# A change to a kernel

A Trainium2 kernel in Tile. Each change is traced through the code before it is run; then its result is given, and at the end why.

## The inputs

From the reference program:

~~~python
D_MODEL = 1024
BATCH = 1
SEQ = 512
DEPTH = 1
GRID_W = 64
CTX_LEN = 256
EPS = 1e-6
MLA_HEADS = 8
MLA_NOPE = 64
MLA_ROPE = 32
MLA_V_HEAD = 64
MLA_Q_LORA = 384
MLA_KV_LORA = 256
MLA_WIDTH = MLA_HEADS * MLA_V_HEAD
MLA_SCALE = (MLA_NOPE + MLA_ROPE) ** -0.5
ROPE_AXIS_DIM = MLA_ROPE // 2
ROPE_THETA = 10000.0
Q_BLOCK = 128
GLA_HEADS = 4
GLA_HEAD_K = 128
GLA_HEAD_V = 128
GLA_KEY = GLA_HEADS * GLA_HEAD_K
GLA_VALUE = GLA_HEADS * GLA_HEAD_V
GLA_QSCALE = GLA_HEAD_K ** -0.5
GATE_RANK = 16
GATE_NORM = 16.0
GLA_CHUNK = 64
D_FF = 2816
CONV_W = 3
IN_SPLITS = (MLA_Q_LORA, MLA_KV_LORA, MLA_ROPE, GLA_KEY, GLA_KEY, GLA_VALUE, GLA_VALUE, 2 * GATE_RANK, 2 * D_MODEL)
IN_COLS = sum(IN_SPLITS)
kernel_name = "hybrid_mla_gla_convglu_dit"
_drawn_inputs = setup_inputs
def setup_inputs(seed: int = 0) -> dict:
    key = jax.random.key(seed)
    ks = jax.random.split(key, 24)
    f32 = jnp.float32
    def normal(k, shape, s=1.0):
        return s * jax.random.normal(k, shape, f32)
    def dense(k, shape, fan_in, gain=1.0):
        return normal(k, shape, gain * fan_in ** -0.5)
    def norm_gain(k, shape):
        return 1.0 + normal(k, shape, 0.05)
    return {
        "x": normal(ks[0], (BATCH, SEQ, D_MODEL)),
        "c": normal(ks[1], (BATCH, D_MODEL)),
        "ctx": normal(ks[2], (BATCH, CTX_LEN, D_MODEL)),
        "c_ctx": normal(ks[3], (D_MODEL,)),
        "w_ada": dense(ks[4], (DEPTH, D_MODEL, 6 * D_MODEL), D_MODEL, 0.5),
        "b_ada": normal(ks[5], (DEPTH, 6 * D_MODEL), 0.01),
        "norm1_g": norm_gain(ks[6], (DEPTH, D_MODEL)),
        "w_in": dense(ks[7], (DEPTH, D_MODEL, IN_COLS), D_MODEL),
        "q_norm_g": norm_gain(ks[8], (DEPTH, MLA_Q_LORA)),
        "w_uq": dense(ks[9], (DEPTH, MLA_Q_LORA, MLA_HEADS * (MLA_NOPE + MLA_ROPE)), MLA_Q_LORA),
        "kv_norm_g": norm_gain(ks[10], (DEPTH, MLA_KV_LORA)),
        "w_ukv": dense(ks[11], (DEPTH, MLA_KV_LORA, MLA_HEADS * (MLA_NOPE + MLA_V_HEAD)), MLA_KV_LORA),
        "gla_w_decay": dense(ks[12], (DEPTH, 2, GATE_RANK, GLA_KEY), GATE_RANK),
        "gla_b_decay": normal(ks[13], (DEPTH, 2, GLA_KEY), 0.1),
        "gla_norm_g": norm_gain(ks[14], (DEPTH, GLA_HEAD_V)),
        "w_br_mla": dense(ks[15], (DEPTH, MLA_WIDTH, D_MODEL), MLA_WIDTH),
        "w_br_gla": dense(ks[16], (DEPTH, GLA_VALUE, D_MODEL), GLA_VALUE),
        "w_out": dense(ks[17], (DEPTH, D_MODEL, D_MODEL), D_MODEL),
        "norm2_g": norm_gain(ks[18], (DEPTH, D_MODEL)),
        "w_up": dense(ks[19], (DEPTH, D_MODEL, 2 * D_FF), D_MODEL),
        "conv_w": dense(ks[20], (DEPTH, CONV_W, CONV_W, D_FF), CONV_W * CONV_W),
        "conv_b": normal(ks[21], (DEPTH, D_FF), 0.01),
        "w_down": dense(ks[22], (DEPTH, D_FF, D_MODEL), D_FF),
        "final_g": norm_gain(ks[23], (D_MODEL,)),
    }
def setup_inputs(seed=0):
    import zlib
    import numpy as np
    out = dict(_drawn_inputs(seed))
    spreads = {}
    factors = {'ctx': 3.775,
     'c_ctx': 3.183,
     'b_ada': 5.415,
     'norm1_g': 4.866,
     'q_norm_g': 8.0,
     'w_uq': 4.111,
     'kv_norm_g': 8.0,
     'gla_w_decay': 3.211,
     'gla_b_decay': 8.0,
     'gla_norm_g': 8.0,
     'norm2_g': 3.533,
     'conv_b': 43.178}
    for name, (base, spread) in spreads.items():
        noise = np.random.default_rng([zlib.crc32(name.encode()), seed]).standard_normal(out[name].shape)
        drawn = base * np.exp(spread * noise) if base else spread * noise
        out[name] = jnp.asarray(drawn.astype(out[name].dtype))
    for name, factor in factors.items():
        out[name] = (out[name] * factor).astype(out[name].dtype)
    return out
~~~

## The kernel

This version passes the check below. Parts that the changes do not touch are left out, as marked.

~~~python
from contextlib import ExitStack
import numpy as np
import concourse.bass as bass
import concourse.tile as tile
from concourse import mybir
from concourse._compat import with_exitstack
F32 = mybir.dt.float32
F32R = mybir.dt.float32r
I32 = mybir.dt.int32
AF = mybir.ActivationFunctionType
ALU = mybir.AluOpType
AX = mybir.AxisListType
T = 512
C = 256
D = 1024
KT = 8
NH = 8
GH = 4
FF = 2816
NF = FF // 128
EPS = 1e-6
ATT_SCALE = 96.0 ** -0.5
GQ_SCALE = 128.0 ** -0.5
CQ, CKV, CKR, CGQ, CGK, CGV, CGR, CLOW, CGA, CGB = (
    0, 384, 640, 672, 1184, 1696, 2208, 2720, 2752, 3776)
ROWS = [("c", 8), ("c_ctx", 8), ("norm1_g", 8), ("b_ada", 48), ("q_norm_g", 3), ("kv_norm_g", 2),
# ... lines 27 to 32 left out
NROWS = _r
NROW1 = ROW0["q_norm_g"]
def _constants():
    k = {}
    i = np.arange(128)
    ident = np.eye(128, dtype=np.float32)
    twice_diag = np.ones((128, 128), np.float32) + ident
    below = ((i[:, None] % 64) < i[None, :64]).astype(np.float32)
    sel = np.zeros((128, 2), np.float32)
# ... lines 42 to 58 left out
NCONST = 128 * 2 + 64 + 2
@with_exitstack
def block_kernel(ctx: ExitStack, tc: tile.TileContext, p, out):
    nc = tc.nc
    V, A, G, PE, SY = nc.vector, nc.scalar, nc.gpsimd, nc.tensor, nc.sync
    cnt = [0]
    def tl(pool, shape, dt, tag, bufs=None):
        cnt[0] += 1
        kw = {} if bufs is None else {"bufs": bufs}
        return pool.tile(shape, dt, name=f"{tag}_{cnt[0]}", tag=tag, **kw)
    cpool = ctx.enter_context(tc.tile_pool(name="cpool", bufs=1))
    small = ctx.enter_context(tc.tile_pool(name="small", bufs=2))
    s4 = ctx.enter_context(tc.tile_pool(name="s4", bufs=30))
    st = ctx.enter_context(tc.tile_pool(name="st", bufs=4))
    psp = ctx.enter_context(tc.tile_pool(name="psp", bufs=4, space=bass.MemoryType.PSUM))
    A.preload_act_table_set("natural_log_exp_and_others")
    def pb():
        return tl(psp, [128, 512], F32, "pb", 4)
    def p2():
        return tl(psp, [128, 1024], F32, "p2", 2)
    def S4(shape, dt=F32R):
        return tl(s4, shape, dt, "s4")
    def S4f():
        return S4([128, 1024], F32)
    def sm(n, tag, bufs=2):
        return tl(small, [128, n], F32, tag, bufs)
    def raw_tile():
        return tl(st, [128, 1024], F32, "raw", 3)
    def whl():
        return tl(st, [128, 1024], F32R, "whi", 4), tl(st, [128, 1024], F32R, "wlo", 4)
    def f(ap):
        return ap.bitcast(F32)
    def tt(eng, out_, a, b, op):
        return eng.tensor_tensor(out=out_, in0=a, in1=b, op=op)
    def sub(eng, out_, a, b):
        eng.tensor_tensor(out=out_, in0=a, in1=b, op=ALU.subtract)
    def split(hi, lo, src, eng=None):
        A.copy(hi, src)
        sub(eng or G, lo, src, f(hi))
    def mm3(o, sh, sl, mh, ml, first, last):
        PE.matmul(o, lhsT=sh, rhs=mh, start=first, stop=False)
        PE.matmul(o, lhsT=sh, rhs=ml, start=False, stop=False)
        PE.matmul(o, lhsT=sl, rhs=mh, start=False, stop=last)
    def mm(o, a, b, first=True, last=True):
        PE.matmul(o, lhsT=a, rhs=b, start=first, stop=last)
    def k3(t_, k, n):
        return t_[:, 0:k * n].rearrange("p (k n) -> p k n", k=k)
    def grp(ap, a):
        return ap.rearrange("p (a b) -> p a b", a=a)
    def rep(ap, a):
        return ap.rearrange("p (a b) -> p a b", a=1).broadcast_to([ap.shape[0], a, ap.shape[1]])
    def each(ap, n):
        return ap.rearrange("p (a b) -> p a b", b=1).broadcast_to([ap.shape[0], ap.shape[1], n])
    def rstd(ss, n, inv_n):
        v, r, t = sm(n, f"rv{n}"), sm(n, f"rr{n}"), sm(n, f"rt{n}")
        V.tensor_scalar(out=v, in0=ss, scalar1=inv_n, scalar2=EPS, op0=ALU.mult, op1=ALU.add)
        V.tensor_scalar(out=r.bitcast(I32), in0=v.bitcast(I32), scalar1=-0.5, scalar2=1597463007.0,
                        op0=ALU.mult, op1=ALU.add)
        V.tensor_scalar(out=v, in0=v, scalar1=-0.5, scalar2=None, op0=ALU.mult)
# ... lines 118 to 123 left out
                tt(V, t, t, v, ALU.mult)
                V.scalar_tensor_tensor(out=r, in0=t, scalar=1.5, in1=r, op0=ALU.add, op1=ALU.mult)
        return r
    def rstd_exp(ss, n, inv_n):
        v, r, t = sm(n, f"rv{n}"), sm(n, f"rr{n}"), sm(n, f"rt{n}")
        V.tensor_scalar(out=v, in0=ss, scalar1=-0.5 * inv_n, scalar2=-0.5 * EPS, op0=ALU.mult, op1=ALU.add)
        A.activation(r, v, AF.Ln, scale=-2.0)
        A.activation(r, r, AF.Exp, scale=-0.5)
        if n == 1:
            V.tensor_scalar(out=t, in0=r, scalar1=r, scalar2=v, op0=ALU.mult, op1=ALU.mult)
            V.tensor_scalar(out=r, in0=t, scalar1=1.5, scalar2=r, op0=ALU.add, op1=ALU.mult)
        else:
            tt(V, t, r, r, ALU.mult)
            tt(V, t, t, v, ALU.mult)
            V.scalar_tensor_tensor(out=r, in0=t, scalar=1.5, in1=r, op0=ALU.add, op1=ALU.mult)
        return r
    def view(name):
        return p[name][0].rearrange("(k p) n -> p k n", p=128)
    w_in, w_ada, w_uq, w_ukv = view("w_in"), view("w_ada"), view("w_uq"), view("w_ukv")
    w_brm, w_brg, w_out, w_up, w_down = (view("w_br_mla"), view("w_br_gla"), view("w_out"), view("w_up"),
                                         view("w_down"))
    def load_cols(w, c0, n=128, k0=0, k1=KT):
        r = raw_tile()
        SY.dma_start(out=k3(r, k1 - k0, n), in_=w[:, k0:k1, c0:c0 + n])
        return r
    def split_w(r, n=1024, eng=None):
        h, l = whl()
        split(h[:, 0:n], l[:, 0:n], r[:, 0:n], eng)
        return h, l
    cst = tl(cpool, [128, NCONST], F32, "cst")
    pcol = tl(cpool, [128, 128], F32, "pcol")
    cwT = tl(cpool, [128, 198], F32, "cwT")
    ident = cst[:, 0:128]
    twice_diag = cst[:, 128:256]
    below = cst[:, 256:320]
    sel = cst[:, 320:322]
    ones = tl(cpool, [128, 128], F32, "ones")
    V.memset(ones, 1.0)
    cstat = tl(cpool, [128, KT, 32], F32, "cstat")
    modsh2 = tl(cpool, [128, 8], F32, "modsh2")
    modsc2 = tl(cpool, [128, 8], F32, "modsc2")
    b1sc = tl(cpool, [128, 8], F32, "b1sc")
    b2sc = tl(cpool, [128, 8], F32, "b2sc")
    def cols(name, j, n):
        return pcol[:, ROW0[name] + j:ROW0[name] + j + n]
    def col(name, j):
        return cols(name, j, 1)
    def mod_part(c0, acc, tile_):
        for k0 in (0, 4):
            r3 = k3(tile_(), 4, 256)
            SY.dma_start(out=r3, in_=w_ada[:, k0:k0 + 4, c0:c0 + 256])
            for k in range(4):
                c_ = cstat[:, k0 + k, 0:1]
                if k0 + k == 0:
                    V.tensor_scalar(out=acc, in0=r3[:, k, :], scalar1=c_, scalar2=None, op0=ALU.mult)
                else:
                    V.scalar_tensor_tensor(out=acc, in0=r3[:, k, :], scalar=c_, in1=acc, op0=ALU.mult, op1=ALU.add)
        return acc
    def mod_small(acc, dst, add_cols, mul_cols):
        ps = pb()
        for i in range(2):
            mm(ps[:, i:i + 1], acc[:, i * 128:(i + 1) * 128], ones[:, 0:1])
        tt(V, dst, ps[:, 0:2], add_cols, ALU.add)
        if mul_cols is not None:
            tt(V, dst, dst, mul_cols, ALU.mult)
    def mod_fin(j, acc):
        j2 = 2 * (j % 4)
        if j < 4:
            mod_small(acc, modsh2[:, j2:j2 + 2], cols("b_ada", 24 + j2, 2), None)
        else:
            mod_small(acc, modsc2[:, j2:j2 + 2], b2sc[:, j2:j2 + 2], cols("norm2_g", j2, 2))
    def mp_tile():
        return sm(256, "mp", 1)
    def mod_norm2(j, tile_):
        return mod_part(3072 + j * 256, mp_tile(), tile_)
    def mod_bcast(acc, dst):
        ps = pb()
        mm(ps[:, 0:256], ones, acc)
        tt(V, dst, dst, ps[:, 0:256], ALU.add)
    hTh = [S4([128, 2, 512]) for _ in range(4)]
    hTl = [S4([128, 2, 512]) for _ in range(4)]
    cTh, cTl = [], []
    def lat(kt, a=0, n=512):
        return hTh[kt // 2][:, kt % 2, a:a + n], hTl[kt // 2][:, kt % 2, a:a + n]
    def cxt(kt, a=0, n=256):
        return cTh[kt // 4][:, kt % 4, a:a + n], cTl[kt // 4][:, kt % 4, a:a + n]
    def tok(kt, t):
        return lat(kt, t * 128, 128) if t < 4 else cxt(kt, (t - 4) * 128, 128)
    def proj(w, ps, tokens=lat, n=512):
        wh, wl = k3(w[0], 8, 128), k3(w[1], 8, 128)
        for k in range(KT):
            h_, l_ = tokens(k)
            mm3(ps[:, 0:n], wh[:, k, :], wl[:, k, :], h_, l_, k == 0, k == 7)
    LF = S4([128, 1024])
    lfs = LF[:, 0:768]
    WD = S4([128, 1024])
    wst, smask = WD[:, 0:512], f(WD)[:, 512:1024]
    oT = [None] * 4
    with tc.tile_pool(name="e1", bufs=1) as e1:
        def EK(n=768, dt=F32):
            return tl(e1, [128, n], dt, "kT", 4)
        def EP():
            return tl(e1, [128, 768], F32, "P", 4)
        qtab = tl(e1, [128, 512], F32, "qtab")
        X0 = tl(e1, [128, 512], F32, "X", 1)
        pk, pk2, pw = X0[:, 0:128], X0[:, 128:256], grp(X0[:, 256:512], 2)
        ktab = tl(e1, [128, 512], F32, "pl", 2)
        V.memset(cstat, 0.0)
        G.memset(f(WD), 0.0)
        def load_rows(eng, name, k):
            src = p[name]
            if name == "c_ctx":
                src = src.rearrange("(a b) -> a b", b=128)
            elif name == "gla_b_decay":
                src = src[0].rearrange("x (a b) -> (x a) b", b=128)
            else:
                src = src.rearrange("x (a b) -> (x a) b", b=128)
            r0 = ROW0[name]
            eng.dma_start(out=pk[r0:r0 + k, :] if r0 < NROW1 else pk2[r0 - NROW1:r0 - NROW1 + k, :], in_=src)
        last = [None]
        def in_turn(out_, in_):
            if last[0] is None:
                last[0] = SY.dma_start(out=out_, in_=in_)
            else:
                with tc.issue_after(last[0].ins):
                    last[0] = SY.dma_start(out=out_, in_=in_)
        def load_ada(j):
            a_, b_ = S4([128, 8, 128], F32), k3(raw_tile(), 8, 128)
            in_turn(a_, w_ada[:, :, j * 128:j * 128 + 128])
            in_turn(b_, w_ada[:, :, 1024 + j * 128:1024 + j * 128 + 128])
            return a_, b_
        kvw = [[S4([128, 4, 256]) for _ in range(2)] for _ in range(2)]
        def load_w(j):
            r = EK()
            in_turn(r[:, 0:640], w_in[:, j, CQ:CQ + 640])
            split(kvw[j // 4][0][:, j % 4, :], kvw[j // 4][1][:, j % 4, :], r[:, 384:640])
            return split_w(r, 384)
        def load_x(t):
            x_t = S4([128, 1024], F32)
            src = p["x"][0, t * 128:(t + 1) * 128, :] if t < 4 else p["ctx"][0, (t - 4) * 128:(t - 3) * 128, :]
            in_turn(x_t, src)
            return x_t
        for i_, (name, k) in enumerate(ROWS):
            load_rows((A if i_ < 4 else G), name, k)
        SY.dma_start(out=cst, in_=p["consts"][:, 0:NCONST])
        xs = [load_x(t) for t in range(2)]
        junk = tl(e1, [128, 1024], mybir.dt.bfloat16, "ph", 2)
        def normalise(t0, n):
            ss = sm(n, f"ssx{n}")
            for t in range(n):
                A.activation(junk, xs[t0 + t], AF.Square, accum_out=ss[:, t:t + 1])
            r_ = rstd_exp(ss, n, 1.0 / D)
            with tc.issue_after(stat.ins):
                for t in range(n):
                    V.tensor_scalar(out=xs[t0 + t], in0=xs[t0 + t], scalar1=r_[:, t:t + 1], scalar2=None, op0=ALU.mult)
        ps0 = pb()
        PE.transpose(ps0[:, 0:16], pk[0:16, :], ident[0:16, 0:16])
        cc = pcol[:, 0:16]
        V.tensor_copy(cc, ps0[:, 0:16])
        se, sc_ = sm(16, "se", 1), sm(16, "sc_", 1)
        A.activation(se, cc, AF.Exp, scale=-1.0)
        V.tensor_scalar(out=se, in0=se, scalar1=1.0, scalar2=None, op0=ALU.add)
        V.reciprocal(sc_, se)
        tt(V, cstat[:, :, 0], cc[:, 0:8], sc_[:, 0:8], ALU.mult)
        stat = tt(V, cstat[:, :, 1], cc[:, 8:16], sc_[:, 8:16], ALU.mult)
        ps0 = pb()
        PE.transpose(ps0[:, 0:NROW1], pk[0:NROW1, :], ident[0:NROW1, 0:NROW1])
        V.tensor_copy(pcol[:, 16:NROW1], ps0[:, 16:NROW1])
        for dst, j in ((b1sc, 8), (b2sc, 32)):
            V.tensor_scalar(out=dst, in0=pcol[:, ROW0["b_ada"] + j:ROW0["b_ada"] + j + 8], scalar1=1.0, scalar2=None,
                            op0=ALU.add)
        shc, scc = tl(small, [128, 8, 2], F32, "shc", 1), tl(small, [128, 8, 2], F32, "scc", 1)
        def modulation(j, ada):
            mp = pb()
            for i in range(2):
                for rnd in range(2):
                    for g in range(4):
                        kt = 2 * g + rnd
                        mm(mp[32 * g:32 * g + 32, 128 * i:128 * i + 128], cstat[:, kt, :], ada[i][:, kt, :], rnd == 0,
                           rnd == 1)
            rows = EP()[:, 0:256]
            V.tensor_copy(rows, mp[:, 0:256])
            mm(mp[:, 256:258], rows[:, 0:128], sel)
            mm(mp[:, 258:260], rows[:, 128:256], sel)
            V.tensor_scalar(out=shc[:, j, :], in0=mp[:, 256:258], scalar1=col("b_ada", j), scalar2=None, op0=ALU.add)
            V.tensor_scalar(out=scc[:, j, :], in0=mp[:, 258:260], scalar1=b1sc[:, j:j + 1], scalar2=col("norm1_g", j),
                            op0=ALU.add, op1=ALU.mult)
        def modulated(j, ctx_, t0=0, n=None):
            n = n or (2 if ctx_ else 4)
            tp = pb()
            for t in range(n):
                PE.transpose(tp[:, t * 128:(t + 1) * 128], xs[4 * ctx_ + t0 + t][:, j * 128:(j + 1) * 128], ident)
            ht = EP()
            A.activation(ht[:, 0:128 * n], tp[:, 0:128 * n], AF.Identity, scale=scc[:, j, ctx_:ctx_ + 1],
                         bias=shc[:, j, ctx_:ctx_ + 1])
            h_, l_ = cxt(j) if ctx_ else lat(j, t0 * 128, n * 128)
            V.tensor_copy(h_, ht[:, 0:128 * n])
            sub(G if ctx_ else V, l_, ht[:, 0:128 * n], f(h_))
        def load_misc():
            r = raw_tile()
            r3 = k3(r, 8, 64)
            SY.dma_start(out=r3[:, :, 0:32], in_=w_in[:, :, CKR:CKR + 32])
            SY.dma_start(out=r3[:, :, 32:64], in_=w_in[:, :, CLOW:CLOW + 32])
            mh, ml_ = S4([128, 8, 128]), S4([128, 8, 128])
            src = k3(raw_tile(), 8, 128)
            V.tensor_copy(src[:, :, 0:32], r3[:, :, 0:32])
            sw_o = src[:, :, 32:64].rearrange("p k (a s d) -> p k a s d", a=2, s=2)
# ... lines 331 to 338 left out
        def decay_weights():
            r = raw_tile()
            for d in range(2):
                SY.dma_start(out=r[64 * d:64 * d + 16, 0:512], in_=p["gla_w_decay"][0, d])
            wd2 = S4([128, 2, 512])
            for d in range(2):
                rw = slice(64 * d, 64 * d + 16)
                split(wd2[rw, 0, :], wd2[rw, 1, :], r[rw, 0:512], V)
            for d in range(2):
                rw = slice(64 * d, 64 * d + 16)
                for n in range(3):
                    SY.dma_start(out=f(wst)[64 * d + 16 * n:64 * d + 16 * n + 16, :], in_=f(wd2)[rw, n % 2, :])
# ... lines 351 to 360 left out
        def kv_w(j, k):
            return [kvw[j // 4][i][:, j % 4, k * 128:(k + 1) * 128] for i in range(2)]
        def latents(j, a, b):
            h_, l_ = lat(j, a, b - a)
            f_, l8 = j == 0 and a == 0, j == 7
            for k in range(2):
                mm3(kb_[k][:, a:b], *kv_w(j, k), h_, l_, f_, l8)
            for k in range(3):
                ws = slice(k * 128, (k + 1) * 128)
                mm3(qb_[k][:, a:b], wj[j][0][:, ws], wj[j][1][:, ws], h_, l_, f_, l8)
# ... lines 371 to 374 left out
        for j in range(8):
# ... lines 376 to 390 left out
            if j == 3:
                normalise(4, 2)
                for _ in range(2):
                    cTh.append(S4([128, 4, 256]))
                    cTl.append(S4([128, 4, 256]))
                decay_weights()
            if j >= 4:
# ... lines 398 to 408 left out
            if j >= 1:
                latents(j, 0, 512)
        def spread(ps, r_, n):
            for t in range(n):
                mm(ps[:, t * 128:(t + 1) * 128], r_[:, t:t + 1].broadcast_to([128, 128]), ident)
        def squares(banks, n):
            sq = [EK() for _ in banks]
            for i, (s_, b_) in enumerate(zip(sq, banks)):
                A.activation(s_[:, 0:128 * n], b_, AF.Square)
                if i:
                    tt(V, sq[0][:, 0:128 * n], sq[0][:, 0:128 * n], s_[:, 0:128 * n], ALU.add)
            return sq[0]
        def factors(sq, n, width):
            ss = pb()
            for t in range(n):
                mm(ss[:, t:t + 1], sq[:, t * 128:(t + 1) * 128], ones[:, 0:1])
            return rstd_exp(ss[:, 0:n], n, 1.0 / width)
        kvLh, kvLl, kvC = S4([128, 2, 512]), S4([128, 2, 512]), S4([128, 4, 256])
        def kvl(k, t=None):
            if t is None:
                return (kvLh[:, k, :], kvLl[:, k, :]), (kvC[:, k, :], kvC[:, 2 + k, :])
            if t < 4:
                return kvLh[:, k, t * 128:(t + 1) * 128], kvLl[:, k, t * 128:(t + 1) * 128]
            a = (t - 4) * 128
            return kvC[:, k, a:a + 128], kvC[:, 2 + k, a:a + 128]
        def kv_norm(banks, rk, n, i):
            rp = pb()
            spread(rp, rk, n)
            rb = EP()
            A.copy(rb[:, 0:128 * n], rp[:, 0:128 * n])
            for k in range(2):
                kn = EP()
                V.scalar_tensor_tensor(out=kn[:, 0:128 * n], in0=banks[k], scalar=col("kv_norm_g", k),
                                       in1=rb[:, 0:128 * n], op0=ALU.mult, op1=ALU.mult)
                split(*kvl(k)[i], kn[:, 0:128 * n], V)
        mps = [None, None]
        def misc(i):
            mps[i] = pb()
            tokens, n = ((lat, 512), (cxt, 256))[i]
            for k in range(KT):
                h_, l_ = tokens(k)
                mm3(mps[i][:, 0:n], mwh[:, k, :], mwl[:, k, :], h_, l_, k == 0, k == 7)
            for d in range(2):
                src = mps[i][64 + 32 * d:96 + 32 * d, 0:n]
                hi = lfs[64 * d:64 * d + 32, 512 * i:512 * i + n]
                A.copy(hi, src)
                sub(V, lfs[64 * d + 32:64 * d + 64, 512 * i:512 * i + n], src, f(hi))
        VV = [S4([128, 1024]) for _ in range(6)]
        wvh, wvl = S4([128, 1024]), S4([128, 1024])
        wkh, wkl = whl()
        for k in range(2):
            r = raw_tile()
            SY.dma_start(out=r, in_=w_ukv[:, k, :])
            r4 = r.rearrange("p (h s d) -> p h s d", h=8, s=2)
            for s, (h_, l_) in ((1, (wvh, wvl)), (0, (wkh, wkl))):
                hv, lv = grp(h_[:, k * 512:(k + 1) * 512], 8), grp(l_[:, k * 512:(k + 1) * 512], 8)
                A.copy(hv, r4[:, :, s, :])
                sub(G, lv, r4[:, :, s, :], f(hv))
        wqh, wql = [], []
        for k in range(3):
            r = raw_tile()
            SY.dma_start(out=r[:, 0:768], in_=w_uq[:, k, :])
            r3 = grp(r[:, 0:768], 8)
            h_, l_ = whl()
            h3, l3 = grp(h_, 8), grp(l_, 8)
            A.copy(h3[:, :, 0:96], r3)
            sub(G, l3[:, :, 0:96], r3, f(h3[:, :, 0:96]))
            for z in (h3, l3):
                src = f(z)[:, :, 64:96].rearrange("p h (a s d) -> p h a s d", a=2, s=2)
                dst = z[:, :, 96:128].rearrange("p h (a s d) -> p h a s d", a=2, s=2)
                for s in range(2):
                    V.tensor_copy(dst[:, :, :, s, :], src[:, :, :, 1 - s, :])
            wqh.append(h3)
            wql.append(l3)
        kps = [None]
        def prep_q(h):
            qp = pb()
            for k in range(3):
                mm3(qp, wqh[k][:, h, :], wql[k][:, h, :], qch[k], qcl[k], k == 0, k == 2)
            X = tl(e1, [128, 512], F32, "X", 1)
            tt(V, X, qp, qtab, ALU.mult)
            q2 = S4([128, 2, 512])
            V.tensor_copy(q2[:, 0, :], X)
            sub(V, q2[:, 1, :], X, f(q2[:, 0, :]))
            return q2
        def prep_k(h):
            i, pr = h % 2, h // 2
            if i == 0:
                kp = p2()
                for (a, b, n) in ((0, 512, 0), (512, 768, 1)):
                    for k in range(2):
                        ws = slice(k * 512 + pr * 128, k * 512 + (pr + 1) * 128)
                        mh, ml = kvl(k)[n]
                        mm3(kp[:, a:b], wkh[:, ws], wkl[:, ws], mh, ml, k == 0, k == 1)
                kps[0] = kp
            A.copy(kTh[i][0:64, :], kps[0][64 * i:64 * i + 64, 0:768])
            sub(V, kTl[i][0:64, :], kps[0][64 * i:64 * i + 64, 0:768], f(kTh[i][0:64, :]))
        def values(t):
            ps = pb()
            for k in range(2):
                sh, sl = kvl(k, t)
                mm3(ps, sh, sl, wvh[:, k * 512:(k + 1) * 512], wvl[:, k * 512:(k + 1) * 512], k == 0, k == 1)
            v4 = VV[t].rearrange("p (r b d) -> p r b d", r=4, b=4)
            p4 = ps.rearrange("p (r i d) -> p r i d", r=4, i=2)
            A.copy(v4[:, :, 0::3, :], p4)
            sub(V, v4[:, :, 1:3, :], p4, f(v4[:, :, 0::3, :]))
# ... lines 515 to 556 left out
        def softmax(h, q2):
            i = h % 2
            P = []
            for n in range(4):
                cs = slice(n * 128, (n + 1) * 128)
                sp = p2()
                for (a, b) in ((0, 512), (512, 768)):
                    mm3(sp[:, a:b], q2[:, 0, cs], q2[:, 1, cs], kTh[i][:, a:b], kTl[i][:, a:b], True, True)
                mx, rs = sm(1, "mx", 4), sm(1, "rs", 4)
                V.tensor_reduce(out=mx, in_=sp[:, 0:768], op=ALU.max, axis=AX.X, negate=True)
                pt = EP()
                A.activation(pt, sp[:, 0:768], AF.Exp, bias=mx, accum_out=rs)
                V.reciprocal(rs, rs)
                G.tensor_scalar(out=pt, in0=pt, scalar1=rs, scalar2=1.0, op0=ALU.mult, op1=ALU.mult)
                P.append(pt)
            return P
        def heads_out(h, po):
            i, pr = h % 2, h // 2
            if i == 0:
                oT[pr] = S4([128, 2, 512])
            rw, ro = slice(64 * i, 64 * i + 64), slice(64 - 64 * i, 128 - 64 * i)
            hi, lo = oT[pr][rw, 0, :], oT[pr][rw, 1, :]
            A.copy(hi, po[rw, :])
            rest = tl(e1, [128, 512], F32, "pl", 2)
            A.copy(rest[rw, :], po[ro, :])
            sub(V, lo, po[rw, :], f(hi))
            tt(G, lo, f(lo), rest[rw, :], ALU.add)
        pend = [None]
        def attend(h, P):
            i, pr = h % 2, h // 2
            po = pb()
            vs = slice(h * 128, (h + 1) * 128)
            for half in range(2):
                for kk in range(3):
                    tp = pb()
                    for m in range(2):
                        for n in range(2):
                            PE.transpose(tp[:, m * 256 + n * 128:m * 256 + (n + 1) * 128],
                                         P[2 * half + n][:, (2 * kk + m) * 128:(2 * kk + m + 1) * 128], ident)
                    ph, pl = tl(e1, [128, 512], F32R, "ph", 2), tl(e1, [128, 512], F32R, "pl", 2)
                    c_ = A.copy(ph, tp)
                    if half == 0 and kk == 1 and pend[0] is not None:
                        with tc.issue_after(c_.ins):
                            heads_out(*pend[0])
                    sub(V, pl, tp, f(ph))
                    for m in range(2):
                        kt = 2 * kk + m
                        for x in (ph, pl):
                            mm(po[:, half * 256:(half + 1) * 256], VV[kt][:, vs], x[:, m * 256:(m + 1) * 256],
                               kt == 0 and x is ph, kt == 5 and x is pl)
                    if (h, half, kk) in between:
                        gla_v(0, between.index((h, half, kk)))
            pend[0] = (h, po)
        glav, wv = [], [None, None]
        between = [(5, 1, 2), (6, 0, 2), (6, 1, 2), (7, 0, 1), (7, 0, 2), (7, 1, 0)]
        def gla_v_weights(half):
            wv[half] = []
            for k0 in (0, 4):
                r = raw_tile()
                SY.dma_start(out=k3(r, 4, 256), in_=w_in[:, k0:k0 + 4, CGV + half * 256:CGV + half * 256 + 256])
                h_, l_ = split_w(r)
                for k in range(4):
                    wv[half].append((k3(h_, 4, 256)[:, k, :], k3(l_, 4, 256)[:, k, :]))
        def gla_v(half, t):
            if half == 0 and t % 2 == 0:
                glav.append(S4([128, 2, 512], F32))
            ps = pb()
            for k in range(KT):
                sh, sl = tok(k, t)
                mm3(ps[:, 0:256], sh, sl, *wv[half][k], k == 0, k == 7)
            A.copy(glav[t // 2][:, t % 2, half * 256:half * 256 + 256], ps[:, 0:256])
        for h in range(NH):
            P = softmax(h, q2s[h])
            if h == 0:
                for t in range(2, 6):
                    values(t)
                q2s.append(prep_q(1))
            if h + 1 < NH:
                prep_k(h + 1)
            if h + 2 < NH:
                q2s.append(prep_q(h + 2))
            if h == 5:
                gla_v_weights(0)
            attend(h, P)
            if h == 6:
                part = mod_norm2(0, raw_tile)
            elif h == 7:
                mod_fin(0, part)
                part = mod_norm2(1, raw_tile)
        heads_out(*pend[0])
        gla_v_weights(1)
        for t in range(6):
            gla_v(1, t)
            if t in (1, 3):
                mod_fin((t + 1) // 2, part)
                part = mod_norm2((t + 3) // 2, raw_tile)
        mod_fin(3, part)
    def sigmoid(dst, ps):
        A.activation(dst, ps, AF.Exp, scale=-1.0)
        A.activation(dst, dst, AF.Ln, bias=1.0)
        A.activation(dst, dst, AF.Exp, scale=-1.0)
    yT = [None] * GH
    m1 = [None] * 4
    gt1 = S4([128, 1024], F32)
    G.dma_start(out=gt1, in_=p["b_ada"][0:1, 2048:3072].broadcast_to([128, 1024]))
    with tc.tile_pool(name="egl", bufs=1) as eg:
        G.memset(smask, 1.0)
        G.memset(grp(smask, 4)[:, :, 0:1], 0.0)
        one_c = ones[:, 0:1].broadcast_to([128, 256])
        def E2(tag, n, bufs):
            return tl(eg, [128, 2, n], F32, tag, bufs)
        def w2():
            return tl(eg, [128, 512], F32, "w2", 2)
        def proj_kq(h):
            wk = split_w(load_cols(w_in, CGK + h * 128))
            kp = p2()
            proj(wk, kp)
            proj(wk, kp[:, 512:768], cxt, 256)
            gk = tl(eg, [128, 768], F32, "gk", 1)
            A.copy(gk, kp[:, 0:768])
            wq = split_w(load_cols(w_in, CGQ + h * 128))
            qp = pb()
            proj(wq, qp)
            gq = tl(eg, [128, 512], F32, "gq", 1)
            A.activation(gq, qp, AF.Copy, scale=GQ_SCALE)
            return gk, gq
        def decay(h):
            zp, zc = p2(), [pb(), pb()]
            T1, T2, C1, C2 = E2("T1", 512, 2), E2("T2", 512, 2), E2("C1", 256, 1), E2("C2", 256, 1)
            for d in range(2):
                rw = slice(64 * d, 64 * d + 64)
                wd = wst[rw, h * 128:(h + 1) * 128]
                mm(zp[:, d * 512:(d + 1) * 512], wd, lfs[rw, 0:512])
                mm(zc[d][:, 0:256], wd, lfs[rw, 512:768])
            z2 = (zp[:, 0:512], zp[:, 512:1024])
            c2 = (zc[0][:, 0:256], zc[1][:, 0:256])
# ... lines 693 to 705 left out
            for d, (mi, la, tot) in enumerate(((63, 127, 255), (64, 0, 0))):
                B4 = grp(T1[:, d, :], 4)
                V.tensor_copy(ml[:, 0, 4 * d:4 * d + 4], B4[:, :, mi])
                V.tensor_copy(ml[:, 1, 4 * d:4 * d + 4], B4[:, :, la])
                sub(V, grp(T2[:, d, :], 4), B4, B4[:, :, mi:mi + 1].broadcast_to([128, 4, 128]))
                V.tensor_scalar(out=C2[:, d, :], in0=C1[:, d, :], scalar1=C1[:, d, tot:tot + 1], scalar2=-1.0,
                                op0=ALU.subtract, op1=ALU.mult)
# ... lines 713 to 718 left out
        def g8(t_):
            return t_.rearrange("p d (a b) -> p (d a) b", a=4)
        def apply(kq, dec):
            gk, gq = kq
            T1, T2, C1, C2, ml = dec
            Qp, Qi = S4([128, 2, 512], F32), S4([128, 2, 512], F32)
            tt(G, C1, rep(gk[:, 512:768], 2), C1, ALU.mult)
            tt(V, Qp, rep(gq, 2), T1, ALU.mult)
            tt(V, T2, rep(gk[:, 0:512], 2), T2, ALU.mult)
            tt(V, g8(T1), g8(T2), each(ml[:, 2, :], 128), ALU.mult)
            tt(V, g8(Qi), g8(Qp), each(ml[:, 0, :], 128), ALU.mult)
            return Qp, Qi
        ORDER = ([0, 1, 2, 3], [3, 2, 1, 0])
        def vh(h, t):
            return glav[t // 2][:, t % 2, h * 128:(h + 1) * 128]
        def to_tokens(dec):
            T1, T2, C1, C2, ml = dec
            tp, tc_ = p2(), pb()
            for d in range(2):
                for t in range(2):
                    PE.transpose(tc_[:, d * 256 + t * 128:d * 256 + (t + 1) * 128], C1[:, d, t * 128:(t + 1) * 128], ident)
            V.tensor_copy(C2, grp(tc_, 2))
            for d in range(2):
                for t in ORDER[d][:3]:
                    PE.transpose(tp[:, d * 512 + t * 128:d * 512 + (t + 1) * 128], T1[:, d, t * 128:(t + 1) * 128], ident)
            A.copy(T1[:, 0, 0:384], tp[:, 0:384])
            A.copy(T1[:, 1, 128:512], tp[:, 640:1024])
        def states(h, dec):
            T1, T2, C1, C2, ml = dec
            up = p2()
            St = tl(eg, [128, 2, 4, 128], F32, "S", 1)
            for d in range(2):
                for t in range(2):
                    mm(up[:, d * 512:d * 512 + 128], C2[:, d, t * 128:(t + 1) * 128], vh(h, 4 + t), t == 0, t == 1)
                for n in range(3):
                    t = ORDER[d][n]
                    mm(up[:, d * 512 + (n + 1) * 128:d * 512 + (n + 2) * 128], T1[:, d, t * 128:(t + 1) * 128], vh(h, t))
            for d in range(2):
                A.copy(St[:, d, ORDER[d][0], :], up[:, d * 512:d * 512 + 128])
            for n in range(3):
                for d in range(2):
                    t, t_ = ORDER[d][n], ORDER[d][n + 1]
                    V.scalar_tensor_tensor(out=St[:, d, t_, :], in0=St[:, d, t, :], scalar=ml[:, 1, 4 * d + t:4 * d + t + 1],
                                           in1=up[:, d * 512 + (n + 1) * 128:d * 512 + (n + 2) * 128],
                                           op0=ALU.mult, op1=ALU.add)
            return St
        def output(h, dec, Q, St):
            K = dec[1]
# ... lines 767 to 769 left out
            for t in range(4):
                c0, c1 = slice(t * 128, t * 128 + 64), slice(t * 128 + 64, t * 128 + 128)
                cs = slice(t * 128, t * 128 + 128)
                mm(xp[:, c0], K[:, 1, cs], Qp[:, 1, c0])
                mm(xp[0:64, c1], K[:, 0, c0], Qp[:, 0, c1])
                mm(xp[64:128, c1], K[:, 1, c1], Qp[:, 1, c1])
                ys = slice(t * 64, t * 64 + 64)
                mm(yp[0:64, ys], K[:, 0, c0], Qp[:, 0, c0])
                mm(yp[64:128, ys], K[:, 0, c1], Qp[:, 0, c1])
            Am = w2()
            tt(V, grp(Am, 4), grp(xp, 4), rep(twice_diag, 4), ALU.mult)
            for hf in range(2):
                rw = slice(64 * hf, 64 * hf + 64)
                V.copy_predicated(grp(Am, 4)[rw, :, rw], below.bitcast(I32).rearrange("p (a b) -> p a b", a=1)[rw]
                                  .broadcast_to([64, 4, 64]), grp(yp[rw, :], 4))
            op = pb()
            for t in range(4):
                cs = slice(t * 128, (t + 1) * 128)
                mm(op[:, cs], Qi[:, 0, cs], St[:, 0, t, :], True, False)
                mm(op[:, cs], Qi[:, 1, cs], St[:, 1, t, :], False, False)
                mm(op[:, cs], Am[:, cs], vh(h, t), False, True)
            on = w2()
            A.activation(on, op, AF.Square)
            so = sm(4, "so")
            V.tensor_reduce(out=so, in_=grp(on, 4), op=ALU.add, axis=AX.X)
            ro = rstd_exp(so, 4, 1.0 / 128)
            tt(V, grp(on, 4), grp(op, 4), each(ro, 128), ALU.mult)
            return on
        def gate(h):
            wr = split_w(load_cols(w_in, CGR + h * 128))
            rp = pb()
            proj(wr, rp)
            gr = tl(eg, [128, 512], F32, "gr", 1)
            sigmoid(gr, rp)
            tt(V, gr, rp, gr, ALU.mult)
            return gr
        def gate_out(h, on, gr):
            tp = pb()
            for t in range(4):
                cs = slice(t * 128, (t + 1) * 128)
                PE.transpose(tp[:, cs], on[:, cs], ident)
            V.scalar_tensor_tensor(out=gr, in0=tp, scalar=col("gla_norm_g", 0), in1=gr, op0=ALU.mult, op1=ALU.mult)
            yT[h] = S4([128, 2, 512])
            split(yT[h][:, 0, :], yT[h][:, 1, :], gr, V)
        def merge_mla(j):
            wga = split_w(load_cols(w_in, CGA + j * 128))
            ga = pb()
            proj(wga, ga)
            sg = tl(eg, [128, 512], F32, "sg", 1)
            sigmoid(sg, ga)
            wbm = split_w(load_cols(w_brm, j * 128, k1=4), 512)
            bm = pb()
            for k in range(4):
                mm3(bm, k3(wbm[0], 4, 128)[:, k, :], k3(wbm[1], 4, 128)[:, k, :], oT[k][:, 0, :], oT[k][:, 1, :], k == 0,
                    k == 3)
            if j % 2 == 0:
                m1[j // 2] = S4([128, 2, 512], F32)
            tt(V, m1[j // 2][:, j % 2, :], bm, sg, ALU.mult)
        dec = decay(0)
        kq = proj_kq(0)
        Q = apply(kq, dec)
        gr = gate(0)
        to_tokens(dec)
        for h in range(GH):
            St = states(h, dec)
            on = output(h, dec, Q, St)
            part = mod_part(2048 + h * 256, mp_tile(), S4f)
            if h + 1 < GH:
                dec = decay(h + 1)
                merge_mla(2 * h)
                kq = proj_kq(h + 1)
            else:
                merge_mla(2 * h)
                merge_mla(2 * h + 1)
            gate_out(h, on, gr)
            if h + 1 < GH:
                Q = apply(kq, dec)
                gr = gate(h + 1)
                to_tokens(dec)
                mod_bcast(part, gt1[:, h * 256:(h + 1) * 256])
                part = mod_norm2(4 + h, S4f)
                merge_mla(2 * h + 1)
                mod_fin(4 + h, part)
    emf = ctx.enter_context(tc.tile_pool(name="emf", bufs=1))
    x2 = [tl(emf, [128, 1024], F32, f"x2{t}") for t in range(4)]
    for t in range(4):
        SY.dma_start(out=x2[t], in_=p["x"][0, t * 128:(t + 1) * 128, :])
    mg = [None] * 8
    wo = []
    def load_wo(k):
        r = raw_tile()
        SY.dma_start(out=r, in_=w_out[:, k, :])
        h_, l_ = S4([128, 1024]), S4([128, 1024])
        split(h_, l_, r, V if k in (5, 7) else G)
        wo.append((h_, l_))
    def up_weights(i):
        return split_w(load_cols(w_up, FF + i * 128)), split_w(load_cols(w_up, i * 128))
    def up_mm(w, ps, a, b):
        for w_, p_ in zip(w, ps):
            wh, wl = k3(w_[0], 8, 128), k3(w_[1], 8, 128)
            for k in range(KT):
                mm3(p_[:, a:b], wh[:, k, :], wl[:, k, :], h2h[k // 2][:, k % 2, a:b], h2l[k // 2][:, k % 2, a:b],
                    k == 0, k == 7)
    with tc.tile_pool(name="emg", bufs=1) as em_:
        def merge_weights(j):
            return (split_w(load_cols(w_in, CGB + j * 128)), split_w(load_cols(w_brg, j * 128, k1=4), 512))
        ahead = merge_weights(0)
        for j in range(8):
# ... lines 878 to 894 left out
            if j == 0:
                mod_bcast(part, gt1[:, 768:1024])
                part = mod_norm2(7, lambda: tl(em_, [128, 1024], F32, "xn", 2))
            elif j == 2:
                mod_fin(7, part)
        for k in range(4, 8):
            load_wo(k)
        h2h = [S4([128, 2, 512]) for _ in range(4)]
        h2l = [S4([128, 2, 512]) for _ in range(4)]
        def w_out_norm(t):
            cs = slice(t * 128, (t + 1) * 128)
            mp = p2()
            for k in range(8):
                for half in range(2):
                    hs = slice(half * 512, (half + 1) * 512)
                    mm3(mp[:, hs], mg[k][:, 0, cs], mg[k][:, 1, cs], wo[k][0][:, hs], wo[k][1][:, hs], k == 0, k == 7)
            xn = tl(em_, [128, 1024], F32, "xn", 2)
            for half in range(2):
                hs = slice(half * 512, (half + 1) * 512)
                tt(V, xn[:, hs], mp[:, hs], gt1[:, hs], ALU.mult)
                tt(V, x2[t][:, hs], x2[t][:, hs], xn[:, hs], ALU.add)
            s2 = sm(1, "s2")
            A.activation(xn, x2[t], AF.Square, accum_out=s2)
            r2 = rstd_exp(s2, 1, 1.0 / D)
# ... lines 919 to 945 left out
        transposed(3, n1)
        w0.append([])
        for c0 in (FF + 256, 256):
            h_, l_ = S4([128, 1024]), S4([128, 1024])
            split(h_, l_, load_cols(w_up, c0))
            w0[2].append((h_, l_))
        z0 = p2()
        ps0.append((z0[:, 0:512], z0[:, 512:1024]))
        up_mm(w0[2], ps0[2], 0, 256)
        for i in range(3):
            up_mm(w0[i], ps0[i], 256, 512)
    with tc.tile_pool(name="eff", bufs=1) as ef:
        fg = tl(ef, [128, 1024], F32, "fg")
        gt2 = tl(ef, [128, 1024], F32, "gt2")
        G.dma_start(out=gt2, in_=p["b_ada"][0:1, 5120:6144].broadcast_to([128, 1024]))
        G.dma_start(out=fg, in_=p["final_g"].rearrange("(a b) -> a b", a=1).broadcast_to([128, 1024]))
        hid, gelu = [], []
        def up_out(i, ps):
            gp, vp = ps
            ac = tl(ef, [128, 512], F32, "ac", 2)
            def cw(dy, dx):
                n = ((dy + 1) * 3 + dx + 1) * NF + i
                return cwT[:, n:n + 1]
# ... lines 969 to 971 left out
            for dy in (-1, 0, 1):
                for dx in (-1, 0, 1):
# ... lines 974 to 977 left out
                    V.scalar_tensor_tensor(out=a3[:, r0:r1, c0:c1], in0=g3[:, r0 + dy:r1 + dy, c0 + dx:c1 + dx],
                                           scalar=cw(dy, dx), in1=a3[:, r0:r1, c0:c1], op0=ALU.mult, op1=ALU.add)
            gelu.append(A.activation(ac, ac, AF.Gelu))
            tt(V, ac, vp, ac, ALU.mult)
            hd = S4([128, 2, 512])
            split(hd[:, 0, :], hd[:, 1, :], ac, V)
            hid.append(hd)
        for i in range(3):
            up_out(i, ps0[i])
        for i in range(3, NF):
            w = up_weights(i)
            if i in (4, 8, 12, 16):
                part = mod_part(5120 + (i - 4) * 64, mp_tile(), raw_tile)
            ps = (pb(), pb())
            up_mm(w, ps, 0, 512)
            up_out(i, ps)
            if i in (5, 9, 13, 17):
                mod_bcast(part, gt2[:, (i - 5) * 64:(i - 1) * 64])
        acc = []
        for t in range(4):
            if t < 2:
                z = p2()
                acc.append([z[:, 0:512], z[:, 512:1024]])
            else:
                acc.append([pb(), pb()])
        def down(k, t, half, w, a=0, n=512):
            cs, hs = slice(t * 128, (t + 1) * 128), slice(half * 512 + a, half * 512 + a + n)
            mm3(acc[t][half][:, a:a + n], hid[k][:, 0, cs], hid[k][:, 1, cs], w[0][:, hs], w[1][:, hs], k == 0,
                k == NF - 1)
        def down_weights(k):
            r = raw_tile()
            SY.dma_start(out=r, in_=w_down[:, k, :])
            return split_w(r)
        NL = 4
# ... lines 1012 to 1014 left out
        for k in range(NF - NL):
            if k in (8, 10, 12, 14):
                r = raw_tile()
                SY.dma_start(out=r, in_=w_down[:, NF - NL + k // 2 - 4, :])
                wl_.append((S4([128, 1024]), S4([128, 1024])))
                split(*wl_[-1], r)
            w = down_weights(k)
            for t in range(4):
                for half in range(2):
                    down(k, t, half, w)
        def residual(eng, t, o_t, a, b, ps):
            tt(V, o_t[:, a:b], ps, gt2[:, a:b], ALU.mult)
            tt(eng, x2[t][:, a:b], x2[t][:, a:b], o_t[:, a:b], ALU.add)
        for t in range(4):
            last = t == 3
            o_t = tl(ef, [128, 1024], F32, "ot", 2)
            parts = [(0, 512), (512, 768), (768, 1024)] if last else [(0, 512), (512, 1024)]
            ss = sm(len(parts), f"ssf{len(parts)}")
            if not last:
                for half in range(2):
                    for n in range(NL):
                        down(NF - NL + n, t, half, wl_[n])
            for i, (a, b) in enumerate(parts):
                if not last:
                    residual(G, t, o_t, a, b, acc[t][i])
                elif i == 0:
                    for n in range(NL):
                        down(NF - NL + n, t, 0, wl_[n])
                    residual(V, t, o_t, a, b, acc[t][0])
                elif i == 1:
                    for n in range(NL):
                        down(NF - NL + n, t, 1, wl_[n], 0, 256)
                    residual(V, t, o_t, a, b, acc[t][1][:, 0:256])
                else:
                    cs = slice(t * 128, (t + 1) * 128)
                    rest = pb()[:, 0:256]
                    for n in range(NL):
                        hd, w = hid[NF - NL + n], wl_[n]
                        mm3(rest, hd[:, 0, cs], hd[:, 1, cs], w[0][:, a:b], w[1][:, a:b], n == 0, n == NL - 1)
                    residual(V, t, o_t, a, b, acc[t][1][:, 256:512])
                    residual(V, t, o_t, a, b, rest)
                A.activation(o_t[:, a:b], x2[t][:, a:b], AF.Square, accum_out=ss[:, i:i + 1])
                if t >= 2:
                    tt(G, x2[t][:, a:b], x2[t][:, a:b], fg[:, a:b], ALU.mult)
            s1 = sm(1, "ssg")
            tt(V, s1, ss[:, 0:1], ss[:, 1:2], ALU.add)
            if last:
# ... lines 1062 to 1073 left out
TC_KW = {"schedule_with_timeline_sim": True}
_INS = ["x", "c", "ctx", "c_ctx", "w_ada", "b_ada", "norm1_g", "w_in", "q_norm_g", "w_uq", "kv_norm_g", "w_ukv",
        "gla_w_decay", "gla_b_decay", "gla_norm_g", "w_br_mla", "w_br_gla", "w_out", "norm2_g", "w_up", "conv_w",
        "conv_b", "w_down", "final_g"]
def kernel(**inputs):
# ... lines 1079 to 1082 left out
    for name in _INS + ["consts"]:
        a = _constants() if name == "consts" else np.ascontiguousarray(inputs[name])
        arrays[f"in_{name}_dram"] = a
        args[name] = nc.dram_tensor(f"in_{name}_dram", a.shape, mybir.dt.from_np(a.dtype), kind="ExternalInput").ap()
    out = nc.dram_tensor("out_0_dram", (1, T, D), F32, kind="ExternalOutput").ap()
# ... lines 1088 to 1092 left out
~~~

## The check

Each version is built for the chip and then run in the instruction-level simulator with its race detector on. The run must end, and the outputs must be finite and agree with the reference within bounds. A version can fail by a data race, a semaphore race, a deadlock, NaN or inf, wrong values, a read of memory that it has not written, or a refusal by the build. The simulator fills memory that was never written with NaN and refuses most reads of bytes that still belong to an earlier tile. Tile gives a tile its slot at its first write; tiles of one tag take their slots in the order in which the code first writes them, while other ready work may be reordered; a deadlock over slots is found when the kernel is built.

## Change 1, to the kernel above

~~~diff
--- before.py
+++ after.py
@@ -157,9 +157,9 @@
     twice_diag = cst[:, 128:256]
     below = cst[:, 256:320]
     sel = cst[:, 320:322]
-    ones = tl(cpool, [128, 128], F32, "ones")
+    ones = tl(cpool, [128, 1], F32, "ones")
     V.memset(ones, 1.0)
-    cstat = tl(cpool, [128, KT, 32], F32, "cstat")
+    csilu = tl(cpool, [128, KT], F32, "csilu")
     modsh2 = tl(cpool, [128, 8], F32, "modsh2")
     modsc2 = tl(cpool, [128, 8], F32, "modsc2")
     b1sc = tl(cpool, [128, 8], F32, "b1sc")
@@ -173,7 +173,7 @@
             r3 = k3(tile_(), 4, 256)
             SY.dma_start(out=r3, in_=w_ada[:, k0:k0 + 4, c0:c0 + 256])
             for k in range(4):
-                c_ = cstat[:, k0 + k, 0:1]
+                c_ = csilu[:, k0 + k:k0 + k + 1]
                 if k0 + k == 0:
                     V.tensor_scalar(out=acc, in0=r3[:, k, :], scalar1=c_, scalar2=None, op0=ALU.mult)
                 else:
@@ -193,12 +193,12 @@
         else:
             mod_small(acc, modsc2[:, j2:j2 + 2], b2sc[:, j2:j2 + 2], cols("norm2_g", j2, 2))
     def mp_tile():
-        return sm(256, "mp", 1)
+        return sm(256, "mp", 2)
     def mod_norm2(j, tile_):
         return mod_part(3072 + j * 256, mp_tile(), tile_)
     def mod_bcast(acc, dst):
         ps = pb()
-        mm(ps[:, 0:256], ones, acc)
+        mm(ps[:, 0:256], ones.broadcast_to([128, 128]), acc)
         tt(V, dst, dst, ps[:, 0:256], ALU.add)
     hTh = [S4([128, 2, 512]) for _ in range(4)]
     hTl = [S4([128, 2, 512]) for _ in range(4)]
@@ -219,6 +219,7 @@
     WD = S4([128, 1024])
     wst, smask = WD[:, 0:512], f(WD)[:, 512:1024]
     oT = [None] * 4
+    cstat = grp(S4f()[:, 0:256], KT)
     with tc.tile_pool(name="e1", bufs=1) as e1:
         def EK(n=768, dt=F32):
             return tl(e1, [128, n], dt, "kT", 4)
@@ -284,7 +285,8 @@
         A.activation(se, cc, AF.Exp, scale=-1.0)
         V.tensor_scalar(out=se, in0=se, scalar1=1.0, scalar2=None, op0=ALU.add)
         V.reciprocal(sc_, se)
-        tt(V, cstat[:, :, 0], cc[:, 0:8], sc_[:, 0:8], ALU.mult)
+        tt(V, csilu, cc[:, 0:8], sc_[:, 0:8], ALU.mult)
+        V.tensor_copy(cstat[:, :, 0], csilu)
         stat = tt(V, cstat[:, :, 1], cc[:, 8:16], sc_[:, 8:16], ALU.mult)
         ps0 = pb()
         PE.transpose(ps0[:, 0:NROW1], pk[0:NROW1, :], ident[0:NROW1, 0:NROW1])
@@ -639,18 +641,16 @@
                 gla_v_weights(0)
             attend(h, P)
             if h == 6:
-                part = mod_norm2(0, raw_tile)
+                parts = [mod_norm2(0, S4f)]
             elif h == 7:
-                mod_fin(0, part)
-                part = mod_norm2(1, raw_tile)
+                parts.append(mod_norm2(1, S4f))
         heads_out(*pend[0])
         gla_v_weights(1)
         for t in range(6):
             gla_v(1, t)
             if t in (1, 3):
-                mod_fin((t + 1) // 2, part)
-                part = mod_norm2((t + 3) // 2, raw_tile)
-        mod_fin(3, part)
+                mod_fin(t // 2, parts[t // 2])
+                parts.append(mod_norm2(t // 2 + 2, S4f))
     def sigmoid(dst, ps):
         A.activation(dst, ps, AF.Exp, scale=-1.0)
         A.activation(dst, dst, AF.Ln, bias=1.0)
@@ -829,6 +829,8 @@
         kq = proj_kq(0)
         Q = apply(kq, dec)
         gr = gate(0)
+        mod_fin(2, parts[2])
+        mod_fin(3, parts[3])
         to_tokens(dec)
         for h in range(GH):
             St = states(h, dec)
~~~

### Trace

1. The hunks in order.
- `ones` goes from [128,128] to [128,1]; the `cpool` tile `cstat` is replaced by `csilu` [128,8].
- `mod_part` reads its scalar from `csilu[:, k0+k]`.
- Tag `mp` of pool `small` goes from 1 slot to 2.
- `mod_bcast` takes `ones.broadcast_to([128,128])` as `lhsT`.
- `cstat` becomes a [128,8,32] view of an `s4` tile.
- `csilu` is written on VectorE and copied into `cstat[:, :, 0]`.
- The end of attention: four `mod_norm2` calls stage through `S4f`; only `mod_fin(0)` and `mod_fin(1)` stay in `e1`.
- `mod_fin(2)` and `mod_fin(3)` move to after `gate(0)` in `egl`.

2. Does any use of `ones` pass column 0? `mod_small`, `factors` and `one_c` read `ones[:, 0:1]`, inside [128,1]. `mod_bcast` reads a step-0 view of K=128 by M=128, fp32 in SBUF, against fp32 `acc` [128,256]. Every element resolves to column 0, written by `V.memset(ones, 1.0)`, so each output row is still the partition sum of `acc`. Partitions come from dim 0 alone. On a step-0 stationary column the Trainium skill does not say; `spread` builds the same form, `r_[:, t:t + 1].broadcast_to([128, 128])` as fp32 `lhsT`, which is evidence of legality and is carried to the last step. Uses of `ones` in the omitted lines cannot be checked.

3. Who writes `csilu` and `cstat` first? `tt(V, csilu, cc[:, 0:8], sc_[:, 0:8], ALU.mult)` fills all 8 columns on 128 partitions; `mod_part` reads columns 0..3, then 4..7, first at h = 6. `grp(S4f()[:, 0:256], KT)` has shape [128,8,32], and `V.memset(cstat, 0.0)` covers those 1024 bytes per partition. The copy then fills column 0 and `stat` column 1. `modulation` reads `cstat[:, kt, :]`, kt 0..7, all within the memset. The new copy sits between two VectorE products, reads the first one's output under a tracked dependency, and `stat` remains the instruction named by `issue_after`.

4. SBUF space, per partition. Freed: `ones` 512 - 4 bytes before padding, and `cstat` 1024 bytes less 32 for `csilu`. Added: one more `mp` slot, 1024 bytes. The net change is near zero or negative, and `s4` stays at 30 slots of 4096 bytes.

5. Tag `mp`, 2 slots, in code order.
- h = 6: mp0 written. h = 7: mp1 written.
- t = 1: `mod_fin(0, parts[0])` reads mp0; `mod_norm2(2)` writes mp2 into that slot.
- t = 3: `mod_fin(1, parts[1])` reads mp1; mp3 follows.
- After `gate(0)`: `mod_fin(2)`, `mod_fin(3)` read mp2, mp3.
- GLA h = 0: mp4 by `mod_part(2048)`, mp5 by `mod_norm2(4)` after `mod_bcast` read mp4.
Each new tile finds a reader of the tile two back earlier in the code, so this tag has no cycle. Column bases are 3072, 3328, 3584, 3840 for j = 0..3, and `mod_fin(j)` writes `modsh2[:, 2j:2j+2]` with `b_ada` columns 24+2j. The pairing of j and `parts[j]` holds, and all 8 columns are written before the second norm.

6. Do mp2 and mp3 survive the close of `e1`? They belong to `small`, entered on `ctx`, as do `s4`, `pcol` and `modsh2`. No `e1` tile is read in the moved calls. The name `parts` is reassigned only in the final `eff` loop, long after its last read here.

7. Does `cstat` overfill `s4` early? Allocated at the start: `hTh`/`hTl` 8, `LF`, `WD`, `cstat`, `kvw` 4, making 15. The six `xs` make 21, `cTh`/`cTl` at most 25, `wd2` at most 26, `mh`/`ml_` 28 if they overlap. One `load_ada` tile at a time gives 29. How far ahead `load_ada` runs and when `load_misc` is called lie in lines 371 to 408, left out, so the peak cannot be closed; the printed count is at most 29 or 30. `cstat` is released after the last `modulation`, its only reader now that `mod_part` uses `csilu`.

8. Do the staging tiles overfill `s4` in attention? Long-lived: 8 + 4 + `LF` + `WD` + `VV` 6 = 20. `wvh`/`wvl` end after h = 0. `kvLh`, `kvLl`, `kvC` end at `prep_k(6)`, issued at h = 5; `prep_k(7)` reads `kps[0]` and none of these. `qch`, `qcl`, `kTh`, `kTl` are allocated in omitted lines; their last projection, `prep_q(7)`, is at h = 5.
- End of h = 6: 20 + `q2s[7]` + `oT[0..2]` + `glav[0..1]` = 26; two staging tiles give 28.
- During h = 7: `oT[3]` and `glav[2]` arrive, `q2s[7]` ends after `softmax`: 27. Staging at the end gives 29.
- t = 1 and t = 3: `VV` has ended, 21 plus 2.
Each staging tile is written by a DMA and read by four VectorE operations into an `mp` tile, so one free slot suffices provided that `mp` tile is obtainable.

9. Can a staging tile be taken early and starve another tile? The DMA depends on nothing but a slot, yet tiles of one tag are first written in code order. At h = 6 the staging tiles follow `glav[1]` and precede `oT[3]`; their readers need mp0, free from the start, so both release without waiting on later code. At h = 7 mp1 is likewise free, which is the purpose of the second slot. At t = 1 no first write of an `s4` tile lies between the h = 7 pair and this pair, so it may load early and hold 2 slots until `mod_fin(0)`. That call needs only mp0 and a `pb` tile in order after `gla_v(1, 1)`, which allocates no `s4` tile since `half == 0` is false. The t = 3 pair waits the same way. The next `s4` tile, `gt1`, has no consumer on that path, so the chain drains.

10. PSUM tag `pb`, 4 slots, at the moved calls. In order: `zc` twice in `decay(0)`, `qp`, `rp`, then two `ps` from `mod_small`, then `tc_`. `zc` is consumed within `decay`, `qp` by `A.activation(gq, ...)`, `rp` by `tt(V, gr, rp, gr)`, all earlier in code. Each `ps` gets two single matmuls in columns 0 and 1; the second start clears bits, not data, and both columns are read by `tt(V, dst, ps[:, 0:2], ...)`. In the t loop `pend[0]`'s `po` was read by `heads_out`, leaving `gla_v` and `mod_small` the rotation.

11. Removed work: the `raw` tag loses eight staging tiles; their only waits were on `raw` slots and on their own readers, so `gla_v_weights(1)` merely gets its tiles sooner.

12. Weighing. No printed line yields a fault certain on any schedule. The open risks are a slot deadlock from `cstat` in the opening phase, where the count is near 30 and partly unseen, and a build refusal of the step-0 `lhsT`. The riskiest new access is that `lhsT` read, whose bytes `V.memset(ones, 1.0)` closes. The version is expected to pass.

Verdict before the run: it passes the check (chance of passing: 77 in 100).

### Result

The version passed the check. It also gave the right result on a Trainium2 chip.

## Why change 1 passed

A near version read memory that it had not written, or went out of bounds:

~~~text
RuntimeError: Attempt to read data for sbuf tensor s4_20_91 (id: 25) accessed memory that's partially uninitialized
~~~

From that version to this one:

~~~diff
--- before.py
+++ after.py
@@ -230,4 +230,5 @@
         pk, pk2, pw = X0[:, 0:128], X0[:, 128:256], grp(X0[:, 256:512], 2)
         ktab = tl(e1, [128, 512], F32, "pl", 2)
+        V.memset(cstat, 0.0)
         G.memset(f(WD), 0.0)
         def load_rows(eng, name, k):
~~~

The rule comes from the check and the message: every byte that a matmul such as `modulation`'s reads must first be written under that tile's name. The change moves `cstat` into an `s4` tile, `grp(S4f()[:, 0:256], KT)`, shape [128, 8, 32]. The copy from `csilu` fills column 0 and `stat` fills column 1, which is 16 of 256 elements per partition. `modulation` reads `cstat[:, kt, :]`, all 32 columns, as `lhsT`. Only `V.memset(cstat, 0.0)` writes the other 240 elements.

The near version lacks that line. The message names `s4_20_91`, and `cstat` is the 20th `tl` call: 9 tiles in `cpool`, 8 for `hTh` and `hTl`, `LF`, `WD`, then `cstat`. "Partially uninitialized" fits two columns written out of 32. The message names no instruction; the reader is likely the first matmul in `modulation`.

On a chip (not run), columns 2 to 31 would produce rows 32g+2 to 32g+31 of `mp`, which `mm(mp[:, 256:258], rows[:, 0:128], sel)` contracts over. Stale NaN or inf there would survive even a zero in `sel`.

Two other risks are closed in the printed code: printed uses of `ones` touch column 0 alone, and two `mp` slots suffice because each `mod_fin` or `mod_bcast` precedes the write that reuses its slot.

The trace in hindsight. The forecast was right. Step 3 decided it: it traced `cstat[:, kt, :]` back to `V.memset(cstat, 0.0)`, the line the near version lacks. Step 8 has false words: it puts the last projection of `kTh` and `kTl` at `prep_q(7)`, h = 5, but `prep_q` does not touch them; `prep_k(7)` writes them at h = 6 and `softmax` reads them at h = 7. Steps 7 and 8 rested on left-out lines: the `s4` peak was left open, and the counts of 26 to 29 leave out `qch`, `qcl`, `kTh` and `kTl`, whose pools are not printed. Step 2 rested on `spread` for the step-0 `lhsT`. The build settles the slot deadlock and the refusal; the chip run shows that the step-0 `lhsT` in `mod_bcast` gives the right sums. Step 12 named that `lhsT` as the riskiest access, while the near version broke on `cstat`.

To carry over. When a zero-padded matmul operand moves to another pool or shrinks to a view, check that a write covers every column the matmul reads, including the padding, before the first read.
